# A change to a kernel

A Trainium2 kernel in raw Bass. Each change is traced through the code before it is run; then its result is given, and at the end why.

## The inputs

From the reference program:

~~~python
D_MODEL = 1024
BATCH = 1
SEQ = 512
DEPTH = 4
N_MIXERS = 3
N_A_LAYERS = (DEPTH + 2) // 3
N_B_LAYERS = (DEPTH + 1) // 3
N_C_LAYERS = DEPTH // 3
NORM_EPS = 1e-6
NEG_BIG = -1e30
LB_FLOOR = 1e-30
A_WIDTH = D_MODEL
A_HEAD_DIM = 128
A_HEADS = A_WIDTH // A_HEAD_DIM
A_CHUNK = 64
B_HEAD_DIM = 64
B_HEADS = D_MODEL // B_HEAD_DIM
B_WIDTH = B_HEADS * B_HEAD_DIM
DILATED_GROUPS = ((128, 1), (512, 4), (2048, 16))
B_N_GROUPS = len(DILATED_GROUPS)
ALIBI_MAX_EXP = 8.0
C_WIDTH = D_MODEL
C_CHUNK = 128
C_GROUPS = 8
C_GROUP_DIM = C_WIDTH // C_GROUPS
kernel_name = 'hybrid_hgrn2_dilated_gmlp'
_drawn_inputs = setup_inputs
def setup_inputs(seed: int = 0) -> dict:
    key = jax.random.key(seed)
    ks = jax.random.split(key, 16)
    nrm = jax.random.normal
    f32 = jnp.float32
    return {
        'x': nrm(ks[0], (BATCH, SEQ, D_MODEL), f32),
        'norm_w': 1.0 + 0.02 * nrm(ks[1], (DEPTH, D_MODEL), f32),
        'a_w_in': nrm(ks[2], (N_A_LAYERS, D_MODEL, 4 * A_WIDTH), f32) * D_MODEL ** -0.5,
        'a_lower_bounds': 0.1 * nrm(ks[3], (N_A_LAYERS, A_WIDTH), f32),
        'a_o_norm_w': 1.0 + 0.02 * nrm(ks[4], (N_A_LAYERS, A_HEAD_DIM), f32),
        'a_w_out': nrm(ks[5], (N_A_LAYERS, A_WIDTH, D_MODEL), f32) * A_WIDTH ** -0.5,
        'b_w_in': nrm(ks[6], (N_B_LAYERS, D_MODEL, (3 * B_N_GROUPS + 1) * B_WIDTH), f32) * D_MODEL ** -0.5,
        'b_q_norm_w': 1.0 + 0.02 * nrm(ks[7], (N_B_LAYERS, B_N_GROUPS, B_HEAD_DIM), f32),
        'b_k_norm_w': 1.0 + 0.02 * nrm(ks[8], (N_B_LAYERS, B_N_GROUPS, B_HEAD_DIM), f32),
        'b_w_out': nrm(ks[9], (N_B_LAYERS, B_WIDTH, D_MODEL), f32) * B_WIDTH ** -0.5,
        'c_w_in': nrm(ks[10], (N_C_LAYERS, D_MODEL, 3 * C_WIDTH), f32) * D_MODEL ** -0.5,
        'c_v_norm_w': 1.0 + 0.02 * nrm(ks[11], (N_C_LAYERS, C_WIDTH), f32),
        'c_v_norm_b': 0.02 * nrm(ks[12], (N_C_LAYERS, C_WIDTH), f32),
        'c_w_s': nrm(ks[13], (N_C_LAYERS, C_GROUPS, C_CHUNK, C_CHUNK), f32) * C_CHUNK ** -0.5,
        'c_b_s': 1.0 + 0.1 * nrm(ks[14], (N_C_LAYERS, C_GROUPS, C_CHUNK), f32),
        'c_w_out': nrm(ks[15], (N_C_LAYERS, C_WIDTH, D_MODEL), f32) * C_WIDTH ** -0.5,
    }
def setup_inputs(seed=0):
    import zlib
    import numpy as np
    out = dict(_drawn_inputs(seed))
    spreads = {}
    factors = {'a_lower_bounds': 8.0,
     'a_o_norm_w': 3.845,
     'b_q_norm_w': 8.0,
     'b_k_norm_w': 8.0,
     'c_v_norm_w': 8.0,
     'c_v_norm_b': 8.0}
    for name, (base, spread) in spreads.items():
        noise = np.random.default_rng([zlib.crc32(name.encode()), seed]).standard_normal(out[name].shape)
        drawn = base * np.exp(spread * noise) if base else spread * noise
        out[name] = __import__('jax').numpy.asarray(drawn.astype(out[name].dtype))
    for name, factor in factors.items():
        out[name] = (out[name] * factor).astype(out[name].dtype)
    return out
~~~

## The kernel

This version passes the check below. Parts that the changes do not touch are left out, as marked.

~~~python
from contextlib import ExitStack
import numpy as np
import concourse.bass as bass
from concourse import mybir
F32 = mybir.dt.float32
F32R = mybir.dt.float32r
U8 = mybir.dt.uint8
ALU = mybir.AluOpType
ACT = mybir.ActivationFunctionType
AX = mybir.AxisListType.X
P = 128
D = 1024
# ... lines 13 to 15 left out
HEADS = D // P
# ... lines 17 to 98 left out
    before = np.where(j >= i, j - i - P, MASKED)
# ... lines 100 to 108 left out
def build(nc, x, norm_w, a_w_in, a_lower_bounds, a_o_norm_w, a_w_out, b_w_in, b_q_norm_w, b_k_norm_w,
# ... lines 110 to 116 left out
    with ctx:
# ... lines 118 to 167 left out
        a_kt = a_q2[:, 1, 0:3 * P].rearrange("p (t c) -> p t c", t=3)
# ... lines 169 to 210 left out
        ps = [ctx.enter_context(nc.psum_tensor(f"ps{n}", [P, S], F32)) for n in (0, 1)]
        scores2 = ctx.enter_context(nc.psum_tensor("scores2", [P, 2 * S], F32))
        ps += [scores2[:, 0:S], scores2[:, S:2 * S]]
        ps += [ctx.enter_context(nc.psum_tensor(f"ps{n}", [P, S], F32)) for n in range(4, 8)]
# ... lines 215 to 218 left out
        spare = ps[7]
        slot_banks = (score, (obank, spare), score, turn)
# ... lines 221 to 271 left out
        kT_ready = sem("kT_ready")
        kT_done = sem("kT_done")
        kv_ready = sem("kv_ready")
# ... lines 275 to 365 left out
        def h_banks(n, t):
            if t == 1:
                return score
            if t == 2:
                return (obank, spare)
# ... lines 371 to 392 left out
        def wide_bank(n, t):
            return acc[t] if t < 2 else ((obank, spare) if n == 2 else score)[t - 2]
# ... lines 395 to 397 left out
        def _(sp):
# ... lines 399 to 414 left out
            def load_layer(n, w, parts):
                per = len(parts)
                def body(j, par, proj, mix, end):
                    if proj:
# ... lines 419 to 460 left out
        def _(pool):
# ... lines 462 to 472 left out
            def layer_a(idx):
                H0 = HEADS * idx
                def body(j, par, proj, mix, end):
# ... lines 476 to 499 left out
                    if proj:
# ... lines 501 to 503 left out
                        if head:
                            pool.wait_ge(kT_ready, head)
# ... lines 506 to 515 left out
        def _(pe):
# ... lines 517 to 552 left out
            def spread_norm():
                for half in range(2):
                    nc.tensor.matmul((obank, spare)[half][:], ones_row, norm_row[:, half * S:(half + 1) * S],
# ... lines 556 to 594 left out
            def lead_in(n):
# ... lines 596 to 613 left out
                if n == 0:
                    pe.wait_ge(h_lo, 6)
                    pe.wait_ge(s_const, 16 * SMALL_CONSTANTS)
                    nc.tensor.transpose(spare[:, 0:40], vec_rows[:], ident[0:40, 0:40]).then_inc(s_vecT, 1)
# ... lines 618 to 642 left out
            def layer_a(n, idx):
                H0 = HEADS * idx
                def body(j, par, proj, mix, end):
# ... lines 646 to 648 left out
                    later = not static(h) or h > H0
                    def turn_v():
                        pe.wait_ge(v_act, h + 1)
                        if later:
# ... lines 653 to 657 left out
                    def own_and_pairs():
                        pe.wait_ge(qk_done, h + 1)
                        if later:
# ... lines 661 to 668 left out
                    def quad_scores(r):
# ... lines 670 to 672 left out
                        if r == 0 and later:
# ... lines 674 to 699 left out
                    def turn_k():
                        pe.wait_ge(keys_moved, h * LEVELS + LEVELS)
                        if later:
                            pe.wait_ge(kT_done, h)
                        for t in range(TT - 1):
                            last = nc.tensor.transpose(spare[:, t * P:(t + 1) * P],
                                                       k_level(2, prev)[:, t * P:(t + 1) * P], ident[:])
                        last.then_inc(kT_ready, 1)
                    def states():
                        pe.wait_ge(kT_done, h + 1)
                        pe.wait_ge(vT_done, h + 1)
                        pe.wait_ge(sd_done, h * KEPT + KEPT)
                        for t in range(TT - 1):
                            last = nc.tensor.matmul(score[0][:, t * P:(t + 1) * P], a_kt[:, t], a_vt[:, t],
                                                    start=True, stop=True)
                        last.then_inc(kv_ready, 1)
                    def values():
                        pe.wait_ge(sd_spread, h * SPREAD + SPREAD)
                        pe.wait_ge(st_step, h * 3 + 3)
                        if later:
# ... lines 720 to 727 left out
                    def turn_o():
# ... lines 729 to 735 left out
                        first = static(i) and i == 0
                        if c == 0 and not first:
                            pe.wait_ge(v_act, i + H0)
                        if c == 1 and not first:
                            pe.wait_ge(gate_done, i + H0)
                        if c == 2:
                            pe.wait_ge(f_act, i + (H0 + 1))
                        if c == 3:
                            pe.wait_ge(q_done, i + (H0 + 1))
                    last_proj = static(i) and i == HEADS - 1
                    def gate_bank(*ks):
                        for k in ks:
                            if k == 0:
                                pe.wait_ge(lo_done, chunk(IN0[n], len(A_PARTS), HEADS // 2 - 1, 1, 3) + 1)
                                pe.wait_ge(q_done, H0 + HEADS)
                            last = feature_step(acc[1][:], a_last_ring(1, 3), k)
                            if k < KT - 1:
                                last.then_inc(h_free, 1)
                            else:
                                last.then_inc(acc_ready, 1)
                    def first_tile(*ks):
                        for k in ks:
                            if k == 0:
                                pe.wait_ge(v_act, h + 1)
                            wide(n, k, (0,))
                    def third_tile(*ks):
                        for k in ks:
                            wide(n, k, (2,))
                    def last_tile(*ks):
                        for k in ks:
                            if k == 0:
                                pe.wait_ge(sd_spread, h * SPREAD + SPREAD)
                            wide(n, k, (3,))
                    def second_tile(*ks):
                        for k in ks:
                            if k == 0:
                                pe.wait_ge(gate_done, h + 1)
                            wide(n, k, (1,))
                    def second_half(*ks):
                        for k in ks:
                            wide(n, k, (2, 3))
                    def scores():
                        own_and_pairs()
                        for r in range(len(QUADS)):
                            quad_scores(r)
                    if mix and not proj:
                        scores()
                        turn_v()
                        gate_bank(3, 4, 5, 6, 7)
                        first_tile(0, 1)
                        second_tile(0, 1)
                        first_tile(2)
                        second_tile(2)
                        first_tile(3)
                        second_tile(3)
                        first_tile(4)
                        second_tile(4)
                        first_tile(5)
                        turn_k()
                        second_tile(5)
                        turn_o()
                        states()
                        last_tile(0, 1, 2)
                        values()
                        third_tile(0, 1, 2)
                        first_tile(6)
                        second_tile(6)
                        second_half(3, 4)
# ... lines 804 to 820 stand in the diff
                        c, k = divmod(ks, KT)
                        if proj and static(i) and i == 0 and c < 2:
                            last = feature_step(acc[c][:, 256:S], a_ring(par, c), k, slice(256, S))
                            if k == KT - 1:
                                last.then_inc(acc_ready, 1)
                        elif proj and not (last_proj and c == 3):
                            if k == 0:
                                pe.wait_ge(lo_done, chunk(IN0[n], len(A_PARTS), j, par, c) + 1)
                                bank_free(c)
                            last = feature_step(acc[c % 2][:], a_ring(par, c), k)
                            if k == KT - 1:
                                last.then_inc(acc_ready, 1)
                        for step in steps.get(ks, ()):
                            step()
                iterations(body)
            def layer_b(n):
                def body(j, par, proj, mix, end):
                    i = j * 2 + par
                    h = i - 1
                    prev = 1 - par
                    later = not static(h) or h > 0
                    def turn_qk(b, h=h, later=later):
                        g, part = divmod(b, 2)
                        if b < 6:
                            pe.wait_ge(qn_done, h * 3 + (g + 1))
                        else:
                            pe.wait_ge(vf_done, h + 1)
                        if b >= 2:
                            pe.wait_ge(qkT_done, h * B_TURNS + (b - 1))
                        elif later:
                            pe.wait_ge((w_copied, w_diff)[b], h)
                        for t in range(TT):
                            of = b_raw[:, g * 4 + t, part * P:(part + 1) * P] if b < 6 else b_vf[:, t * P:(t + 1) * P]
                            last = nc.tensor.transpose(turn[b % 2][:, t * P:(t + 1) * P], of, ident[:])
                        last.then_inc(qkT_ready, 1)
                    def scores(w):
                        stream = w // 2
                        if w % 2 == 0:
                            pe.wait_ge(qkT_done, h * B_TURNS + (6 if stream else 2))
                        if w == 0 and later:
                            pe.wait_ge(s_biased, h * B_SLOTS - 1)
                        if w == 1 and later:
                            pe.wait_ge(mg_sub, h)
                            pe.wait_ge(t_copied, h)
                        if w == 2:
                            pe.wait_ge(s_biased, h * B_SLOTS + 1)
                        if w == 3:
                            pe.wait_ge(pT_act, h * B_SLOTS + 2)
                            pe.wait_ge(pT_dve, h * B_SLOTS + 2)
                        for k in range(2):
                            u = 2 * w + k
                            t = u % TT
                            tile = slice(t * P, (t + 1) * P)
                            for g in (1, 2) if stream else (0,):
                                for e in range(2):
                                    head = slice(e * 64, e * 64 + 64)
                                    if stream:
                                        to, keys = slice((g - 1) * P, g * P), tile
                                    else:
                                        to, keys = slice(keys_from(u), 2 * P), slice(max(t - 1, 0) * P, (t + 1) * P)
                                    last = nc.tensor.matmul(slot_half(slot_banks[w][e], k)[:, to], b_qk[head, 2 * g, tile],
                                                            b_qk[head, 2 * g + 1, keys], start=True, stop=True)
                                    if k == 1 and g != 1:
                                        last.then_inc(s_ready, 1)
                    def turn_p(w):
                        pe.wait_ge(p_done, h * B_SLOTS + (w + 1))
                        if w == 2:
                            pe.wait_ge(s_biased, h * B_SLOTS + B_SLOTS)
# ... lines 889 to 897 left out
                    def values(w):
# ... lines 899 to 904 left out
                        for at in range(keys_from(w), 4 * P, P):
# ... lines 906 to 908 left out
                            for e in range(2):
                                head = slice(e * 64, e * 64 + 64)
                                last = nc.tensor.matmul((obank, spare)[stream][head, t * P:(t + 1) * P], v[:, head],
# ... lines 912 to 943 left out
                    if mix and not proj:
# ... lines 945 to 958 left out
                        values(0)
                        scores(3)
                        values(1)
# ... lines 962 to 969 left out
                        values(2)
                        values(3)
                        second_half(4, 5, 6)
                        return
                    steps = {}
                    if mix:
                        for b in range(B_TURNS):
                            steps.setdefault(QK_TURNS[b], []).append(lambda b=b: turn_qk(b))
                        for w in range(B_SLOTS):
                            steps.setdefault(SCORES_AT[w // 2], []).append(lambda w=w: scores(w))
                        for w in range(B_SLOTS):
                            steps.setdefault(VALUES_AT[w // 2], []).append(lambda w=w: values(w))
                            steps.setdefault(TURN_AT[w], []).append(lambda w=w: turn_p(w))
                        steps[57] = [turn_lse]
                    if static(i) and i == HEADS - 1:
                        steps[74] = [lambda: turn_qk(0, i, True)]
                        steps[77] = [lambda: turn_qk(1, i, True)]
# ... lines 987 to 991 left out
                    for ks in range(begin, B_BANKS * KT):
                        v, k = divmod(ks, KT)
                        if proj:
# ... lines 995 to 1015 left out
                        for step in steps.get(ks, ()):
# ... lines 1017 to 1078 left out
        def _(act):
            def split_hi(slot, landed_at, ring, n):
                act.wait_ge(raw_landed[slot], landed_at)
                nc.scalar.activation(w_hi[:, ring], raw[:, slot], ACT.Copy).then_inc(hi_done, 1)
# ... lines 1083 to 1109 left out
            def first_norm():
                square(0, 0)
                square(0, 1)
                h_hi_parts(0, 0)
                split_first(0, (0,))
                h_hi_parts(0, 1)
                for half in range(2):
                    if half == 0:
                        act.wait_ge(nrow_spread, 2)
                    nc.scalar.activation(norm_b[:, half * S:(half + 1) * S], (obank, spare)[half][:],
                                         ACT.Copy).then_inc(nrow_copied, 1)
                square(0, 2)
                split_first(0, (1,))
                square(0, 3)
                h_hi_parts(0, 2)
                h_hi_parts(0, 3)
            def norm(n):
                if n == 0:
                    first_norm()
                    return
                for t in range(TT):
                    square(n, t)
                    if n == 1 and t == 3:
                        split_first(1, (3,))
                    if t:
                        h_hi_parts(n, t - 1)
                    if n == 1 and t == 2:
                        act.wait_ge(out_ready, OUT_UNITS - 1)
                        split_first(1, (2,))
                    if n == 1 and t == 3:
                        set_hi(0)
                h_hi_parts(n, TT - 1)
                if n == 1:
                    set_hi(1)
            def set_hi(t):
                if t == 0:
                    act.wait_ge(out_ready, OUT_UNITS)
                act.wait_ge(h_hi, 8 + 2 * t + 2)
                nc.scalar.activation(spread(op_hi, t), gathered(e_hi, t), ACT.Copy).then_inc(op_hi_set, 1)
            def h_hi_part(n, t, half):
                act.wait_ge(xT_done, 8 * n + 2 * t + half + 1)
                nc.scalar.activation(h_part(hi_bufs, n, t, half), turned_part(n, t, half),
                                     ACT.Copy).then_inc(h_hi, 1)
            def h_hi_parts(n, t):
                for half in range(2):
                    h_hi_part(n, t, half)
            def split_y(n, k):
                act.wait_ge(y_done, KT * n + k + 1)
                nc.scalar.activation(op_hi[:, k], y[:, k], ACT.Copy).then_inc(y_hi, 1)
            def output_chunks(n):
                split_out(n, (7,))
                if n + 1 < layers:
                    act.wait_ge(out_ready, OUT_UNITS * n + WIDE)
                    split_first(n + 1, (0, 1, 2, 3) if n == 1 else (0, 1))
            def layer_a(n, idx):
                H0, A0, per = HEADS * idx, ACC0[n], len(A_PARTS)
                def body(j, par, proj, mix, end):
                    i = j * 2 + par
                    h = i + (H0 - 1)
                    later = not static(h) or h > H0
                    def gate_sigmoid():
                        act.wait_ge(acc_ready, i * 4 + A0)
                        if not static(h) or h > 0:
                            act.wait_ge(gate_done, h)
                        nc.scalar.activation(a_sig[:, 1], acc[1][:], ACT.Sigmoid).then_inc(g_act, 1)
                    def freed_y(*ks):
                        for k in ks:
                            act.wait_ge(h_free, (KT - 1) * (2 * idx) + k + 1)
# ... lines 1178 to 1189 stand in the diff
                            act.wait_ge(rs_done, of)
                        nc.scalar.activation(a_ss[:, 1], a_ss[:, 0], ACT.Sqrt, scale=1.0 / P,
                                             bias=eps[:]).then_inc(oroot_done, 1)
                    def spread_windows():
                        act.wait_ge(sd_done, h * KEPT + KEPT)
                        for w in range(WINDOWS):
                            of = slice(w * WINDOW, (w + 1) * WINDOW)
                            last = nc.scalar.activation(a_sd[of, :, of], a_sw[of], ACT.Copy)
                        last.then_inc(sd_spread, 1)
                    def keep_blocks():
                        act.wait_ge(g_ready, h * G_STEPS + G_STEPS)
                        act.wait_ge(sd_done, h * KEPT + 5)
                        if later:
                            act.wait_ge(o_ready, h)
                        for group, tiles, w, at in ((0, slice(0, 2), 0, 0), (1, slice(2, 4), 0, 0), (2, slice(0, 3), 1, 0),
                                                    (3, slice(3, 4), 1, 0), (3, slice(0, 4), 2, 64)):
                            wide, count = (3 - w) * WINDOW, tiles.stop - tiles.start
                            at += QUAD_AT[-1][1]
                            of = score[1][group * WINDOW:(group + 1) * WINDOW, at:at + count * wide]
                            last = nc.scalar.activation(a_sd[w * WINDOW:(w + 1) * WINDOW, tiles, (w + 1) * WINDOW:],
                                                        of.rearrange("p (t c) -> p t c", t=count), ACT.Copy)
# ... lines 1211 to 1216 stand in the diff
                        keep_blocks()
                        root(h - 1)
                        split_out(n, (4,))
                        spread_windows()
                    if proj:
                        if static(i) and i == 0:
                            if n:
                                act.wait_ge(out_ready, OUT_UNITS * n)
                        else:
                            act.wait_ge(acc_ready, i * 4 + A0)
                        ring = a_last_ring if static(i) and i == HEADS - 1 else a_ring
                        split_chunks(IN0[n], per, j, par, (2, 3), ring)
                        act.wait_ge(acc_ready, i * 4 + (A0 + 1))
                        if not (static(i) and i < 2):
                            act.wait_ge(g_ready, i * G_STEPS + G_STEPS * (H0 - 1))
                        if not (static(i) and i + H0 == 0):
                            act.wait_ge(kf_done, i + H0)
                        nc.scalar.activation(a_t[:, par, 0:S], acc[0][:], ACT.Sigmoid)
                        nc.scalar.activation(a_sig[:, 2], acc[0][:], ACT.Sigmoid, scale=-1.0).then_inc(f_act, 1)
                        if last_proj:
                            split_out(n, (0,))
                        if mix:
                            keep_blocks()
                            spread_windows()
                        act.wait_ge(acc_ready, i * 4 + (A0 + 2))
                        if not (static(i) and i + H0 == 0):
                            act.wait_ge(q_done, i + H0)
# ... lines 1244 to 1257 stand in the diff
                    if last_proj:
                        act.wait_ge(acc_ready, i * 4 + (A0 + 3))
                        split_out(n, (2,))
                    if proj:
                        act.wait_ge(acc_ready, i * 4 + (A0 + 3))
                        if not (static(i) and i < 2):
                            act.wait_ge(vT_ready, i + (H0 - 1))
                        nc.scalar.activation(a_v[:, par], acc[0][:], ACT.Copy).then_inc(v_act, 1)
                    if last_proj:
                        split_out(n, (3,))
                    if mix:
                        act.wait_ge(o_ready, h + 1)
                        if not static(h) or h > 0:
                            act.wait_ge(oms_done, h)
                        nc.scalar.activation(a_sq, obank[:].rearrange("p (t c) -> p t c", t=TT),
                                             ACT.Square).then_inc(sq_done, 1)
                        if not last_proj:
                            root(h)
                iterations(body)
            def layer_b(n):
                B0, per = ACC0[n], len(B_PARTS)
                def body(j, par, proj, mix, end):
                    i = j * 2 + par
                    h = i - 1
                    later = not static(h) or h > 0
                    prev = 1 - par
                    def qk_out(b, h=h, later=later):
                        act.wait_ge(qkT_ready, h * B_TURNS + (b + 1))
                        if later:
                            act.wait_ge(s_ready, h * 8)
                            if b < 2:
                                act.wait_ge(bo_ready, h * B_SLOTS)
                        g, part = divmod(b, 2)
                        col = 18 + 3 * part + g
                        of, to = turn[b % 2][:], b_qk[:, b]
                        if g < 2 and static(h) and h == 0:
                            of, to = by_tile(turn[b % 2]), (tile_token, tile_residue)[g](to)
                        elif g == 0:
                            of, to = by_residue(turn[b % 2]), by_token(to)
                        nc.scalar.activation(to, of, ACT.Copy, scale=vec[:, col:col + 1]).then_inc(qkT_done, 1)
                    def v_out():
                        act.wait_ge(qkT_ready, h * B_TURNS + B_TURNS)
                        if later:
                            act.wait_ge(bo_ready, h * B_SLOTS - 2)
                        nc.scalar.activation(b_v0, turn[0][:].rearrange("p (t c) -> p t c", t=TT),
                                             ACT.Copy).then_inc(qkT_done, 1)
                    def exps(w, units):
                        act.wait_ge(m_done, h * B_SLOTS + (w + 1))
                        if later:
                            act.wait_ge(l_done, h * B_SLOTS + (w + 1 - B_SLOTS))
                        for k in units:
                            u = 2 * w + k
                            for e in range(2):
                                p = b_s[w % 2][:, k, e, keys_from(u):]
                                nc.scalar.activation(p, p, ACT.Exp, bias=b_m[:, 2 * u + e:2 * u + e + 1],
                                                     accum_out=b_l[:, 2 * u + e:2 * u + e + 1]).then_inc(e_done, 1)
                    def p_out(w):
                        act.wait_ge(pT_ready, h * 8 + (2 * w + 1))
                        if w > 1 or w == 0 and later:
                            act.wait_ge(bo_ready, h * B_SLOTS + w - 1)
                        first = keys_from(w)
                        nc.scalar.activation(b_p[w][:, 0, first:], turn[0][:, first:], ACT.Copy).then_inc(pT_act, 1)
                    def log_sums():
                        act.wait_ge(e_done, h * 16 + 16)
                        if later:
                            act.wait_ge(lse_done, h)
                        nc.scalar.activation(b_lnl, b_l, ACT.Ln).then_inc(lnl_done, 1)
                    def weight_copy():
                        act.wait_ge(lseT_ready, h * 2 + 1)
                        if later:
                            act.wait_ge(mg_mul, h)
                        nc.scalar.activation(b_w, turn[0][:], ACT.Copy).then_inc(w_copied, 1)
# ... lines 1330 to 1332 left out
                    def dilated_out():
                        act.wait_ge(bo_ready, h * B_SLOTS + B_SLOTS)
                        if later:
                            act.wait_ge(mg_add, h)
                        nc.scalar.activation(by_token(b_t), by_residue(spare), ACT.Copy).then_inc(t_copied, 1)
                    def gate_sigmoid():
                        act.wait_ge(bgate_done, h + 1)
                        if later:
                            act.wait_ge(y_done, h + KT * n)
                        nc.scalar.activation(b_sg, b_g[:, prev], ACT.Sigmoid).then_inc(sg_done, 1)
                    def unit(u):
# ... lines 1344 to 1349 left out
                        else:
# ... lines 1351 to 1354 left out
                            last = nc.scalar.activation(to, bank[:, 256:512].rearrange("p (g c) -> p g c", g=2), ACT.Copy)
                        last.then_inc(u_act, 1)
                    def group0_v():
                        act.wait_ge(acc_ready, i * B_BANKS + (B0 + V0_BANK + 1))
                        if mix:
                            act.wait_ge(qkT_ready, h * B_TURNS + B_TURNS)
                        nc.scalar.activation(by_token(b_vf), by_residue(acc[0]), ACT.Copy).then_inc(vf_done, 1)
                    def gate():
# ... lines 1363 to 1365 left out
                        nc.scalar.activation(by_token(b_g[:, par]), by_residue(acc[1]), ACT.Copy).then_inc(bgate_done, 1)
# ... lines 1367 to 1379 left out
                    if mix and not proj:
# ... lines 1381 to 1387 left out
                        v_out()
# ... lines 1389 to 1413 left out
                    if proj:
# ... lines 1415 to 1436 left out
                    if mix:
                        for b in range(B_TURNS):
                            plan.append((QK_TURNS[b] + 1, v_out if b == 6 else lambda b=b: qk_out(b)))
# ... lines 1440 to 1455 left out
            def layer_c(n):
                C0 = ACC0[n]
                def weights_out():
                    act.wait_ge(cwT_ready, 1)
                    for half in range(2):
                        last = nc.scalar.activation(c_wt[:, half * 4:half * 4 + 4],
                                                    turn[half][:].rearrange("p (g c) -> p g c", g=4), ACT.Copy)
# ... lines 1463 to 1523 left out
        def _(dve):
# ... lines 1525 to 1534 left out
            def scale(n, t):
# ... lines 1536 to 1542 left out
                for half in range(2):
# ... lines 1544 to 1546 left out
                    weight = (obank, spare)[half][:] if n == 0 and t < 2 else norm_b[:, cols]
# ... lines 1548 to 1607 left out
            def bounds():
                steps = [0]
                def step(ins):
                    steps[0] += 1
                    ins.then_inc(bound_step, 1)
                    dve.wait_ge(bound_step, steps[0])
                dve.wait_ge(s_vecT, 1)
                nc.vector.tensor_copy(vec[:], spare[:, 0:40]).then_inc(vec_step, 1)
# ... lines 1616 to 1633 left out
            def layer_a(n, idx):
# ... lines 1635 to 1639 left out
                def body(j, par, proj, mix, end):
# ... lines 1641 to 1643 left out
                    later = not static(h) or h > H0
# ... lines 1645 to 1721 left out
                    def spread_before():
                        if later:
# ... lines 1724 to 1745 left out
                    def carry():
                        dve.wait_ge(kv_ready, h + 1)
                        if later:
                            dve.wait_ge(o_ready, h)
                        nc.vector.tensor_copy(a_st[:, 0], score[0][:, 0:P]).then_inc(st_step, 1)
                        for t in (1, 2):
                            dve.wait_ge(st_step, h * 3 + t)
                            decay = a_t[:, prev, 2 * S - 8 + t:2 * S - 7 + t]
                            nc.vector.scalar_tensor_tensor(a_st[:, t], a_st[:, t - 1], decay,
                                                           score[0][:, t * P:(t + 1) * P],
                                                           ALU.mult, ALU.add).then_inc(st_step, 1)
                    def o_squares(of):
                        dve.wait_ge(sq_done, of + 1)
                        nc.vector.tensor_reduce(a_ss[:, 0], a_sq, AX, ALU.add).then_inc(oms_done, 1)
                    def o_norm(of):
                        dve.wait_ge(oroot_done, of + 1)
                        nc.vector.reciprocal(a_ss[:, 2], a_ss[:, 1]).then_inc(rs_done, 1)
                        dve.wait_ge(rs_done, of + 1)
                        if not static(of) or of > H0:
                            dve.wait_ge(oT_ready, of)
                        nc.vector.tensor_tensor(a_on, obank[:].rearrange("p (t c) -> p t c", t=TT),
                                                a_ss[:, 2].unsqueeze(2).to_broadcast([P, TT, P]),
                                                ALU.mult).then_inc(on_done, 1)
                    def into_y():
                        dve.wait_ge(oT_ready, h)
                        nc.vector.scalar_tensor_tensor(y[:, i - 2], turn[1][:], vec[:, 16 + idx:17 + idx],
                                                       a_gate[:, par], ALU.mult, ALU.mult).then_inc(y_done, 1)
                    last_proj = static(i) and i == HEADS - 1
                    ring = a_last_ring if last_proj else a_ring
                    def keep(*which):
                        for n in which:
                            if n:
                                kept(n)
                            if n == 0:
                                keep_own()
                            elif n == 1:
                                keep_pairs()
                            else:
                                keep_quad((n - 2) // 3, (n - 2) % 3 + 1)
                    if mix and not proj:
                        split_lo_out(n, 2)
                        split_lo_out(n, 3)
                        split_y(n, 0)
                        split_y(n, 1)
                        spread_before()
                        taken(2)
                        keep(0)
                        split_y(n, 2)
                        keep(1)
                        taken(3)
                        keep(2, 3, 4)
                        gate()
                        split_y(n, 3)
                        keep(5)
                        move_queries(5, a_q2[:, 0], h, prev, 3)
                        keep(6)
                        move_queries(6, a_q2[:, 0], h, prev, 4)
                        keep(7)
                        o_squares(h - 1)
                        split_y(n, 4)
                        split_y(n, 5)
                        o_norm(h - 1)
                        into_y()
                        carry()
                        split_y(n, 6)
                        for c in (4, 5, 6):
                            split_lo_out(n, c)
                        o_squares(h)
                        o_norm(h)
                        return
                    if mix:
# ... lines 1817 to 1825 stand in the diff
                            dve.wait_ge(s_mask, 16)
                        spread_before()
                        taken(2)
                        keep(0, 1)
                        taken(3)
                        keep(2, 3, 4)
                    split_lo_chunk(IN0[n], len(A_PARTS), j, par, 3, ring)
                    if last_proj:
                        split_lo_out(n, 0)
                    forget()
                    for level in range(3):
                        if mix:
                            keep(5 + level)
                        decays((level,))
                    if mix:
                        move_queries(5, a_q2[:, 0], h, prev, 3)
                        move_queries(6, a_q2[:, 0], h, prev, 4)
                    query()
                    decays((3, 4))
                    products()
                    decays((5, 6))
# ... lines 1847 to 1852 stand in the diff
                        for c in (0, 1):
                            split_lo_chunk(IN0[n], len(A_PARTS), j if par == 0 else j + 1, 1 - par, c, a_ring)
                    move_queries(0, a_q[:, par], head, par, 0)
                    far_queries(0)
                    farthest_queries(0)
                    if mix and not last_proj:
                        o_squares(h)
                    next_queries(0)
                    if mix and not last_proj:
                        o_norm(h)
                    for r in range(1, len(QUADS)):
                        far_queries(r)
                        farthest_queries(r)
                        if r == 1:
                            next_queries(1)
                iterations(body)
            def layer_b(n):
                B0 = ACC0[n]
                dve.wait_ge(s_dist, 16)
                def body(j, par, proj, mix, end):
                    i = j * 2 + par
                    h = i - 1
                    prev = 1 - par
                    later = not static(h) or h > 0
                    def unit(u):
                        bank = acc[UNIT_BANK[u] % 2]
                        t = u % TT
                        dve.wait_ge(u_act, i * B_UNITS + (u + 1))
                        if mix and t == 0:
                            dve.wait_ge(qkT_ready, h * B_TURNS + (4 if u < TT else 6))
                        if u < TT:
                            nc.vector.tensor_copy(b_raw[:, 0:2 * TT].rearrange("p (g t) c -> p g t c", g=2)[:, :, t],
                                                  bank[:].rearrange("p (g c) -> p g c", g=2))
                        else:
                            nc.vector.tensor_copy(b_raw[:, 2 * TT + t], bank[:, 0:256])
                        if u == 0 and not (static(i) and i == 0):
                            dve.wait_ge(broot_done, i)
                        if u < TT:
                            to = b_ss[:, 0:32].rearrange("p (g t c) -> p g t c", g=2, t=TT)[:, :, t]
                            nc.vector.tensor_reduce(to, b_sq.rearrange("p (g c d) -> p g c d", g=2, c=4),
                                                    AX, ALU.add).then_inc(u_dve, 1)
                        else:
                            nc.vector.tensor_reduce(b_ss[:, 32 + 4 * t:36 + 4 * t],
                                                    b_sq[:, 0:256].rearrange("p (c d) -> p c d", c=4),
                                                    AX, ALU.add).then_inc(u_dve, 1)
                    def invert(at=0, of=slice(0, 3 * TT * 4)):
                        dve.wait_ge(broot_done, i + 1 + at)
                        nc.vector.reciprocal(b_rs[:, of], b_rs[:, of]).then_inc(brs_done, 1)
                    def norm_qk(groups=(0, 1, 2), at=0):
                        dve.wait_ge(brs_done, i + 1 + at)
                        for g in groups:
                            q = b_raw[:, g * 4:g * 4 + 4].rearrange("p t (c d) -> p (t c) d", c=4)
                            r = b_rs[:, g * 16:g * 16 + 16].unsqueeze(2).to_broadcast([P, 16, 64])
                            nc.vector.tensor_tensor(q, q, r, ALU.mult).then_inc(qn_done, 1)
                    def bias(w):
                        stream = w // 2
                        to_s = b_s[w % 2]
                        if w > 1 or later:
                            dve.wait_ge(pT_ready, h * 8 + 2 * (w - 1))
                        for e in range(2):
                            dve.wait_ge(s_ready, h * 8 + (2 * w + e + 1))
                            for g in (1, 2) if stream else (0,):
                                to = slice((g - 1) * P, g * P) if stream else slice(0, 2 * P)
                                dist = b_dist[:, 2 * P * stream:][:, to]
                                ratio = slope[:, bass.ds(h * 2 + (16 * g + e), 1)]
                                of = slot_banks[w][e][:].rearrange("p (k c) -> p k c", k=2)
                                if w == 0:
                                    nc.vector.scalar_tensor_tensor(to_s[:, 0, e, P:], dist[:, P:], ratio, of[:, 0, P:],
# ... lines 1921 to 1953 left out
                    def p_out(w):
                        dve.wait_ge(pT_ready, h * 8 + (2 * w + 2))
                        if w > 1 or w == 0 and later:
# ... lines 1957 to 1959 left out
                    def log_weights():
# ... lines 1961 to 1963 left out
                        if later:
# ... lines 1965 to 1981 left out
                    def into_y():
                        dve.wait_ge(mg_sub, h + 1)
                        dve.wait_ge(w_sig, h + 1)
                        nc.vector.tensor_tensor(b_d, b_d, b_w, ALU.mult).then_inc(mg_mul, 1)
                        dve.wait_ge(mg_mul, h + 1)
                        nc.vector.tensor_tensor(b_d, b_d, b_t, ALU.add).then_inc(mg_add, 1)
                        dve.wait_ge(mg_add, h + 1)
                        dve.wait_ge(bg_done, h + 1)
                        nc.vector.tensor_tensor(y[:, h], b_d, b_sg, ALU.mult).then_inc(y_done, 1)
                    if mix and not proj:
# ... lines 1992 to 2017 left out
                        into_y()
                        return
                    plan = []
                    if proj:
# ... lines 2022 to 2042 left out
                    if mix:
# ... lines 2044 to 2052 left out
                        plan.append((64, into_y))
# ... lines 2054 to 2190 left out
~~~

## The check

Each version is built for the chip and then run in the instruction-level simulator with its race detector on. The run must end, and the outputs must be finite and agree with the reference within bounds. A version can fail by a data race, a semaphore race, a deadlock, NaN or inf, wrong values, a read of memory that it has not written, or a refusal by the build. The simulator fills memory that was never written with NaN and refuses most reads of bytes that still belong to an earlier tile.

## Change 1, to the kernel above

~~~diff
--- before.py
+++ after.py
@@ -804,17 +804,15 @@
                         return
                     steps = {}
                     if mix:
-                        steps[1] = [turn_v]
+                        steps[17] = [turn_v, turn_k]
+                        steps[20] = [turn_o, states] if end else [states]
+                        steps[25] = [values]
                         steps[6] = [scores]
-                        steps[21] = [turn_k]
-                        steps[23] = [states]
-                        steps[27] = [values]
                     if last_proj:
                         for k in range(3):
-                            steps[24 + k] = [lambda k=k: gate_bank(k)]
-                    if end:
-                        steps.setdefault(3, []).append(turn_o)
+                            steps.setdefault(24 + k, []).append(lambda k=k: gate_bank(k))
                     if end and not mix:
+                        steps[3] = [turn_o]
                         for k in (KT - 3, KT - 2):
                             steps[3].append(lambda k=k: wide(n, k, (2, 3)))
                     for ks in range(len(A_PARTS) * KT):
@@ -1178,12 +1176,18 @@
                             split_y(n, k)
                     if mix and proj:
                         gate_sigmoid()
-                    if mix:
+                    def v_out():
                         act.wait_ge(vT_ready, h + 1)
                         if later:
                             act.wait_ge(o_ready, h)
                         nc.scalar.activation(a_vt, turn[0][:].rearrange("p (t c) -> p t c", t=TT),
                                              ACT.Copy).then_inc(vT_done, 1)
+                    def k_out():
+                        act.wait_ge(kT_ready, h + 1)
+                        if later:
+                            act.wait_ge(kv_ready, h)
+                        nc.scalar.activation(a_kt, spare[:, 0:3 * P].rearrange("p (t c) -> p t c", t=3),
+                                             ACT.Copy).then_inc(kT_done, 1)
                     def root(of):
                         act.wait_ge(oms_done, of + 1)
                         if not static(of) or of > 0:
@@ -1211,6 +1215,7 @@
                         last.then_inc(sd_spread, 1)
                     last_proj = static(i) and i == HEADS - 1
                     if mix and not proj:
+                        v_out()
                         freed_y(0, 1, 2)
                         gate_sigmoid()
                         freed_y(3, 4, 5)
@@ -1244,14 +1249,13 @@
                         nc.scalar.activation(a_sig[:, 0], acc[1][:], ACT.Sigmoid).then_inc(q_act, 1)
                         if last_proj:
                             split_out(n, (1,))
-                        else:
+                        if mix:
+                            v_out()
+                            k_out()
+                        if not last_proj:
                             split_chunks(IN0[n], per, j if par == 0 else j + 1, 1 - par, (0, 1), a_ring)
-                    if mix:
-                        act.wait_ge(kT_ready, h + 1)
-                        if later:
-                            act.wait_ge(kv_ready, h)
-                        nc.scalar.activation(a_kt, spare[:, 0:3 * P].rearrange("p (t c) -> p t c", t=3),
-                                             ACT.Copy).then_inc(kT_done, 1)
+                    if mix and not proj:
+                        k_out()
                     if mix and not proj:
                         freed_y(6)
                         split_out(n, (5, 6))
@@ -1817,9 +1821,9 @@
                         gate()
                     if proj:
                         split_lo_chunk(IN0[n], len(A_PARTS), j, par, 2, ring)
-                    if end:
-                        into_y()
                     if not proj:
+                        if end:
+                            into_y()
                         return
                     if mix:
                         if static(h) and h == 0:
@@ -1847,6 +1851,8 @@
                     pair_products()
                     if mix:
                         carry()
+                    if end:
+                        into_y()
                     if last_proj:
                         split_lo_out(n, 1)
                     else:
~~~

### Trace

1. The diff, hunk by hunk.
 - PE steps: `turn_v` moves 1→17, `turn_k` 21→17, `turn_o` 3→20 (in mixed bodies), `states` 23→20, `values` 27→25. `gate_bank` joins through `setdefault`. Banks turn[0], turn[1], spare, score[0], obank; semaphores vT_ready, kT_ready, oT_ready, kv_ready, o_ready.
 - ACT: `v_out` and `k_out` become functions (a_vt, a_kt, vT_done, kT_done).
 - ACT tail: `v_out()` comes first in the `mix and not proj` branch.
 - ACT projecting body: both run after the q sigmoid, before `split_chunks(... (0, 1), a_ring)`. The tail keeps `k_out` in its old place.
 - DVE: early `into_y()` stays only in bodies without projection.
 - DVE: in projecting bodies `into_y()` follows `carry()` (y, turn[1], a_gate, y_done).

2. Step table by hand, KT = 8, so c0 is ks 0–7, c1 8–15, c2 16–23, c3 24–31. At i=0 (neither mix nor end) there are no head steps. At i=1, end is false: {6: scores, 17: turn_v, turn_k, 20: states, 25: values}. In a middle body 20 is `[turn_o, states]`. At i=7 entries 24 and 26 are gate steps and 25 is `[values, gate_bank(1)]`, so nothing is overwritten. For `end and not mix`, `steps[3] = [turn_o]` exists before the append. Every function runs once per head.

3. Do `turn_k` and `states` lose a wait by moving earlier? Bank and ring waits come only at `if k == 0`, that is ks 16 and ks 24. Old ks 21 and new ks 17 both follow the ks 16 waits (`lo_done`, `f_act`), with none between. Old 23 and new 20 also have none between. `values` at 25 and 27 both follow ks 24. The bank and ring waits ahead of these three are therefore not reduced.

4. `scores` at ks 6 now runs without `turn_v` and `turn_o` before it. Were their waits covering score banks? `turn_v` waits `v_act, h + 1`; `bank_free(0)` waits `v_act, i + H0`, the same number, at ks 0. `own_and_pairs` has `qk_done, h + 1` and a printed `if later:` whose body is left out. The tail calls `scores()` first, ahead of both turns, so those waits must be enough at i=8 with the same banks. The previous head's `values` also waited `st_step, (h-1)*3 + 3`, so carry(h-1) has finished reading score[0]. Nothing remains uncovered in the printed lines.

5. Can `states` at 20 wait for something PE gives only after ks 20? The old step 23 ran after the ks 23 matmul and its `acc_ready` increment, so this is a real change. For i=3, A0=0: PE has issued acc_ready 14 (c0, c1). ACT waits 12, 13 for f, then keep_blocks and spread_windows, then 14, then the q sigmoid, `v_out`, `k_out`; only afterwards does it wait 15. Hence kT_done is reachable with acc_ready 14. Had `k_out` stayed after `split_chunks`, it would still precede the 15 wait.

6. At i=7, `split_out(n, (1,))` precedes `v_out`. It follows acc_ready +2, and `split_out(n, (2,))` has its own +3 wait before it, so the ring waits are explicit per bank. `k_out` was already after `split_out` 1, so the raw slots give no new dependency for k. v now has it too, but `states` needed both anyway.

7. `sd_done` at KEPT for ks 20: DVE runs keep 0–4, split_lo 3, forget, keep 5–7. Forget wants f_act (acc_ready +1, given at ks 7), and keeps want the scores of ks 6. The body of `taken` is left out; it also runs in the tail, where `scores()` comes before `gate_bank(3, 4, 5, 6, 7)` gives the `acc_ready` of c3. No printed line ties it to acc_ready +3.

8. `values` at 25 waits sd_spread and `st_step, h*3+3`. Carry follows query and products on DVE; these need q from acc_ready +2, already given. `pool.wait_ge(kT_ready, head)` is met by turn_k at ks 17 of the same body. It comes earlier than before, so it lengthens no chain.

9. ACT lost its early `o_ready, h` wait before the f sigmoid writes a_t and a_sig. Body i-1 ended with `act.wait_ge(o_ready, h + 1)` at its own h, which is the same value h now. Closed for i≥2; at i=1 `later` is false. The lost `vT_ready` is followed by acc_ready +1 from ks 7. Ring slots for `split_chunks (2, 3)` rest on `acc_ready, i*4 + A0`, still ahead of them.

10. a_kt is `a_q2[:, 1, 0:3 * P]`. Could the earlier `k_out` overwrite queries that the scores still read? It waits `kT_ready, h + 1`, set by a transpose issued after scores; PE matmuls complete in program order by the Trainium skill's TensorE page. The far and next queries of the new head come after `carry()`, which waits `kv_ready, h + 1`, so `states` has read a_kt. Rewriting a_kt next time waits `kv_ready, h`. Both directions hold.

11. turn[0]: v_out reads it after vT_ready h+1; a_vt's previous readers are covered by o_ready h. spare: k_out reads after kT_ready h+1, and the next turn_k waits `kT_done, h`. ACT PSUM reads with a Copy into SBUF are legal, with the same operands as before.

12. `into_y` at i=3 waits oT_ready h; PE gives it at ks 20, before `states`, and DVE has just passed carry, which needed `states`. No cycle. It reads a_gate[:, par]; the same body's gate belongs to head h, the other parity. The next write of `a_gate[:, par]` is in body 4, behind the `oroot_done` wait of `o_norm(h)`, which ACT raises only after waiting for the `oms_done` that `o_squares(h)` gives after `into_y`.

13. turn[1] reuse: turn_o of body i+1 must follow into_y of body i. Its waits are partly left out, but ks 0 of body i+1 waits `lo_done` for chunk 0, which DVE increments after the new into_y. `o_norm(h)` waits `oT_ready, of` before rewriting a_on, also after it. Closed.

14. a_on now lives until ks 20 rather than ks 3, and DVE no longer waits for oT_ready before its products. Is a_on a view over scratch written there? Its definition is left out. a_sq, if shared, is written after o_ready h+1, hence after turn_o. No printed write reaches a_on in that interval.

15. y_done counts: i=2..7 give six, i=8 gives the seventh, i=9 the eighth through the `if not proj` branch. obank: the old turn_o and the new one both precede values, so the squares and norm of h-1 are done.

16. Weighing: no cycle, no missing order and no changed arithmetic turns up. The riskiest new access is ACT writing a_kt over a_q2[:, 1] earlier, closed by `act.wait_ge(kT_ready, h + 1)` and `dve.wait_ge(kv_ready, h + 1)`. The remaining doubt is the unseen storage of a_on. The forecast is that the version passes.

Verdict before the run: it passes the check (chance of passing: 80 in 100).

### Result

The version passed the check. It also gave the right result on a Trainium2 chip.

## Why change 1 passed

A near version deadlocked:

~~~text
DeadlockException: Deadlock detected!
simulate(): machine quiescent with 14 timeline(s) still parked — deadlock:
  Core 0: PE waits for DVE, DVE waits for PE.
  Core 0: PE is stuck at I-2458 (EventSemaphore, just before kernel.py:683): far_done (Sem163) is 46 and must be >= 48. DVE I-12449 (TensorTensor, kernel.py:1698) would add 1, but comes 3 instructions after I-12444, where DVE is stuck; 49 more instructions would add to it.
  Core 0: DVE is stuck at I-12444 (TensorCopy, kernel.py:1720): o_ready (Sem166) is 6 and must be >= 7. PE I-2584 (Matmult, kernel.py:725) would 
~~~

From that version to this one:

~~~diff
--- before.py
+++ after.py
@@ -811,5 +811,5 @@
                     if last_proj:
                         for k in range(3):
-                            steps[24 + k] = [lambda k=k: gate_bank(k)]
+                            steps.setdefault(24 + k, []).append(lambda k=k: gate_bank(k))
                     if end and not mix:
                         steps[3] = [turn_o]
~~~

The easiest place to break was the table of head steps at `last_proj`. `values` now sits in `steps[25]`, and the gate loop writes keys 24, 25 and 26. The line `steps.setdefault(24 + k, []).append(lambda k=k: gate_bank(k))` appends, so body i=7 runs `values` and then `gate_bank(1)` at ks 25.

The near version assigned `steps[24 + k] = [...]`, which replaced `[values]`. In layer 0, bodies i=1 to 6 run `values` for heads 0 to 5, so `o_ready` reaches 6. Head 6 belongs to body i=7 and gets none. The message shows exactly that: `o_ready` is 6 and must be >= 7. PE's next matmul that would raise it, I-2584, comes after I-2458, where PE waits for `far_done`. The DVE instruction that would raise `far_done` comes after I-12444, which is stuck on `o_ready`. The exact DVE function is not printed; it is likely the query moves for head 7 in body i=7.

The rule comes from the code: assigning a dictionary entry discards the list already there. The kernel before the change had `values` at 27, with `turn_k` and `states` at 21 and 23, so its plain assignment met no occupied key. The moved head steps keep their semaphore waits.

The trace in hindsight. The forecast was right. Step 2 decided it: "25 is `[values, gate_bank(1)]`, so nothing is overwritten" is the property that the near version lacked. Step 5 recounts correctly, and so do the bank and ring waits of step 3.

Step 13 is false in scope: "ks 0 of body i+1 waits `lo_done` for chunk 0". For i=7 the next body is the tail, i=8, which has no such ks 0, and body 7 runs `split_lo_out(n, 1)` instead of splitting chunk 0. The printed candidate there is the tail's `pe.wait_ge(gate_done, h + 1)` before `turn_o`; the increment itself is left out.

Steps 7, 13 and 14 rested partly on left-out lines. The pass with the race detector and the right chip result show no fault from the longer life of `a_on`, the doubt left open in steps 14 and 16.

To carry over. When a change moves a step to another key of a per-iteration schedule, list every later write to that key in each special body, here `last_proj`, and check whether it appends or replaces; a replaced producer can show up as a semaphore that stays short, here by one.
